# A change to a kernel

A Trainium2 kernel in raw Bass. Each change is traced through the code before it is run; then its result is given, and at the end why.

## The inputs

From the reference program:

~~~python
D_MODEL = 1024
BATCH = 1
SEQ = 512
DEPTH = 1
DEC_BATCH = 8
DEC_SEQ = 8
PAST_LEN = 2048
PAGE_SIZE = 128
R_HEAD_DIM = 64
R_HEADS = D_MODEL // (2 * R_HEAD_DIM)
R_WIDTH = R_HEADS * R_HEAD_DIM
DECAY_LORA = 64
AAA_LORA = 64
GATE_LORA = 128
LNX_EPS = 64e-5
F_HEAD_DIM = 64
F_HEADS = D_MODEL // (2 * F_HEAD_DIM)
F_WIDTH = F_HEADS * F_HEAD_DIM
Q_BLOCK = 128
N_EXPERTS = 64
TOP_K = 6
N_GROUPS = 8
TOPK_GROUPS = 4
EXPERT_FF = 256
SHARED_FF = 256
ROUTED_SCALE = 2.5
NORM_EPS = 1e-6
OFF_R = 0
OFF_K = OFF_R + R_WIDTH
OFF_V = OFF_K + R_WIDTH
OFF_WLO = OFF_V + R_WIDTH
OFF_ALO = OFF_WLO + DECAY_LORA
OFF_GLO = OFF_ALO + AAA_LORA
R_COLS = OFF_GLO + GATE_LORA
OFF_FQ = R_COLS
OFF_FK = OFF_FQ + F_WIDTH
OFF_FV = OFF_FK + F_WIDTH
OFF_FF = OFF_FV + F_WIDTH
OFF_GR = OFF_FF + F_HEADS
OFF_GF = OFF_GR + D_MODEL
IN_COLS = OFF_GF + D_MODEL
kernel_name = 'rwkv7_fox_moe_adaln_step'
F32 = jnp.float32
~~~

The reference program's inputs, by name, type and shape:

~~~text
x_prompt: float32 [1, 512, 1024]
x_sample: float32 [8, 8, 1024]
c_prompt: float32 [1, 1024]
c_sample: float32 [8, 1024]
cache_k: float32 [160, 128, 8, 64]
cache_v: float32 [160, 128, 8, 64]
cache_logf: float32 [160, 128, 8]
page_table: int32 [8, 16]
state_wkv: float32 [8, 8, 64, 64]
state_shift: float32 [8, 1024]
w_ada: float32 [1024, 6144]
b_ada: float32 [6144]
norm1_g: float32 [1024]
w_in: float32 [1024, 5384]
mu_shift: float32 [1792]
w0: float32 [512]
w_w2: float32 [64, 512]
a0: float32 [512]
w_a2: float32 [64, 512]
w_g2: float32 [128, 512]
k_k: float32 [512]
k_a: float32 [512]
r_k: float32 [8, 64]
lnx_w: float32 [512]
lnx_b: float32 [512]
b_f: float32 [8]
w_br_r: float32 [512, 1024]
w_br_f: float32 [512, 1024]
w_out: float32 [1024, 1024]
norm2_g: float32 [1024]
w_router: float32 [1024, 64]
e_bias: float32 [64]
w_exp_gate: float32 [64, 1024, 256]
w_exp_up: float32 [64, 1024, 256]
w_exp_down: float32 [64, 256, 1024]
w_sh_gate: float32 [1024, 256]
w_sh_up: float32 [1024, 256]
w_sh_down: float32 [256, 1024]
normf_g: float32 [1024]
~~~

## The kernel

This version passes the check below. Parts that the changes do not touch are left out, as marked.

~~~python
from contextlib import ExitStack
import numpy as np
import concourse.bass as bass
from concourse import mybir
ALU = mybir.AluOpType
ACT = mybir.ActivationFunctionType
AX = mybir.AxisListType
F32 = mybir.dt.float32
I32 = mybir.dt.int32
U32 = mybir.dt.uint32
D = 1024
DC = D // 128
NP_ = 512
NB = 8
NS = 8
NSM = NB * NS
NT = NP_ + NSM
NTP = NP_ // 128
NTT = NTP + 1
# ... lines 20 to 30 left out
NE = 64
TOPK = 6
EFF = 256
ROUTED_SCALE = 2.5
# ... lines 35 to 41 stand in the diff
       'state_wkv', 'state_shift', 'w_ada', 'b_ada', 'norm1_g', 'w_in', 'mu_shift', 'w0', 'w_w2', 'a0', 'w_a2',
       'w_g2', 'k_k', 'k_a', 'r_k', 'lnx_w', 'lnx_b', 'b_f', 'w_br_r', 'w_br_f', 'w_out', 'norm2_g', 'w_router',
       'e_bias', 'w_exp_gate', 'w_exp_up', 'w_exp_down', 'w_sh_gate', 'w_sh_up', 'w_sh_down', 'normf_g']
OUTS = [('y_prompt', (1, NP_, D)), ('y_sample', (NB, NS, D)), ('k_prompt', (1, NP_, H, HD)),
# ... lines 46 to 50 left out
def build(nc, t, o):
    ctx = ExitStack()
    with ctx:
        ARENA = 53100
        arena = ctx.enter_context(nc.sbuf_tensor("arena", [128, ARENA], F32))
        psum = ctx.enter_context(nc.psum_tensor("psum", [128, 8, 512], F32))
        def view(off, *dims):
            n = int(np.prod(dims))
            assert off + n <= ARENA, (off, dims)
            a = arena[:, off:off + n]
            if len(dims) == 2:
                a = a.rearrange("p (a b) -> p a b", a=dims[0])
            elif len(dims) == 3:
                a = a.rearrange("p (a b c) -> p a b c", a=dims[0], b=dims[1])
            return a
# ... lines 66 to 70 left out
        def sem(name):
            return ctx.enter_context(nc.semaphore(name))
        def scratch(name, shape, dt=F32):
            return nc.dram_tensor(name, shape, dt).ap()
        ident, ones = take(128), take(128)
# ... lines 76 to 89 left out
        ss, rstd = take(8), take(8)
# ... lines 91 to 106 left out
        small0 = at[0]
# ... lines 108 to 162 left out
        x1 = view(QKV0, NTT, D)
        bc2 = view(PM0, 3, 2, D)
        h2 = view(small0 + 2 * 2304, NTT, D)
        h2D = scratch("h2D", (NT, D))
# ... lines 167 to 172 left out
        def route(*dims):
            a = view(rt[0], *dims)
            rt[0] += int(np.prod(dims))
            assert rt[0] <= PM0 + RCH * NT
            return a
        score, biased, masked = route(NTT, NE), route(NTT, NE), route(NTT, NE)
        top8, gtop, gscore, gmask, gpen = route(NTT, 8, 8), route(NTT, 8), route(NTT, 8), route(NTT, 8), route(NTT, 8)
        gidx_u, gidx = route(NTT * 8).bitcast(U32).rearrange("p (a b) -> p a b", a=NTT), route(NTT, 8)
        geq = route(NTT, 8, 4)
        etop, eidx_u, eidx = route(NTT, 8), route(NTT * 8).bitcast(U32).rearrange("p (a b) -> p a b", a=NTT), route(NTT, 8)
        onehot, prod = route(NTT, TOPK, NE), route(NTT, TOPK, NE)
        chosen, rank, over = route(NTT, NE), route(NTT, NE), route(NTT, NE)
# ... lines 185 to 203 stand in the diff
        sile, acte, acteT = [[view(PM0 + 2048 + 256 * (2 * j + k), 256) for k in range(2)] for j in range(3)]
        acteT = [a.rearrange("p (c s) -> p c s", c=2) for a in acteT]
        ykb = [view(ring0 + 6144 * k, TOPK, D) for k in range(2)]
        g2b, nfb = view(small0 + 9728, 2, D), view(small0 + 9728 + 2048, D)
        rho, khat, vT = PM[:, 0:NPAIR], PM[:, NPAIR:2 * NPAIR], PM[:, 2 * NPAIR:3 * NPAIR]
        modD = scratch("modD", (NB + 1, 6 * D))
# ... lines 210 to 230 left out
        sq1, ms1, sqrt1, h_ready = sem("sq1"), sem("ms1"), sem("sqrt1"), sem("h_ready")
        tr1, ev1 = sem("tr1"), sem("ev1")
# ... lines 233 to 258 left out
        sc_out, nw_ps, nw_out = sem("sc_out"), sem("nw_ps"), sem("nw_out")
        vq_mm, ot_ps, yf_out = sem("vq_mm"), sem("ot_ps"), sem("yf_out")
        br_landed, mg_ps, mg_sg, mg_out = sem("br_landed"), sem("mg_ps"), sem("mg_sg"), sem("mg_out")
# ... lines 262 to 267 stand in the diff
        hx_v = sem("hx_v")
        y_a = sem("y_a")
        y_stored, idx_g, idx_s = [sem(f"y_stored{k}") for k in range(2)], sem("idx_g"), sem("idx_s")
# ... lines 271 to 277 stand in the diff
            return 14 * i + 2 * m + g + 1
        def lvp(i, m, g):
            return 12 * i + 2 * (m - 1) + g + 1
# ... lines 281 to 287 left out
        def _(sp):
            def load(dst, src, s):
                sp.dma_start(dst, src).then_inc(s, 16)
            def store(dst, src, s=out_sem):
                sp.dma_start(dst, src).then_inc(s, 16)
            load(cT[:, 0, :], t['c_prompt'].rearrange("b (p c) -> p (b c)", c=DC), c_landed)
            load(cT[:, 1:NB + 1, :], t['c_sample'].rearrange("b (p c) -> p b c", c=DC), c_landed)
            def weights(n):
                kind, j = blocks[n]
# ... lines 297 to 300 left out
                if kind == "ada":
                    src = t['w_ada'].rearrange("(p c) n -> p c n", c=DC)[:, :, 512 * j:512 * j + 512]
                elif kind == "in":
                    a, b = in_cols[j]
                    slot = slot[:, :, 0:b - a]
                    src = t['w_in'].rearrange("(p c) n -> p c n", c=DC)[:, :, a:b]
                elif kind == "gate":
                    src = t['w_in'].rearrange("(p c) n -> p c n", c=DC)[:, :, j:j + 512]
                elif kind == "out":
                    src = t['w_out'].rearrange("(c p) n -> p c n", p=128)[:, :, 512 * j:512 * j + 512]
                elif kind == "shared":
                    slot = slot.rearrange("p c n -> p (c n)")
                    load(slot[:, 0:2048].rearrange("p (c n) -> p c n", c=DC), t['w_sh_gate'].rearrange("(p c) n -> p c n", c=DC), w_landed[n % 3])
                    slot, src = slot[:, 2048:4096].rearrange("p (c n) -> p c n", c=DC), t['w_sh_up'].rearrange("(p c) n -> p c n", c=DC)
                elif kind == "down":
                    slot = slot.rearrange("p c n -> p (c n)")
                    load(slot[:, 2048:2560].rearrange("p (c n) -> p c n", c=DC), t['w_router'].rearrange("(p c) n -> p c n", c=DC), w_landed[n % 3])
                    slot, src = slot[:, 0:2048].rearrange("p (c n) -> p c n", c=2), t['w_sh_down'].rearrange("(p c) n -> p c n", c=2)
# ... lines 319 to 340 left out
            sp.wait_ge(h_ready, NTP)
            store(o['shift_prompt'], x_all[127:128, NTP - 1, :], shift_out)
            sp.wait_ge(h_ready, NTT)
# ... lines 344 to 372 left out
            for p in range(NPAIR):
                for half in range(2):
                    sp.wait_ge(w_out_, 2 + 2 * p + half)
# ... lines 376 to 420 left out
            for k, j in enumerate((2, 3, 4)):
                load(bc2[:, k, 0, :], modD[0:1, j * D:j * D + D].broadcast_to([128, D]), bc_landed)
                for b in range(NB):
                    load(bc2[8 * b:8 * b + 8, k, 1, :],
                         modD[b + 1:b + 2, j * D:j * D + D].broadcast_to([8, D]), bc_landed)
            for n in range(25, 28):
                weights(n)
            for i in range(NTT):
                sp.wait_ge(h_ready, 5 + i + 1)
                store(h2D[128 * i:128 * i + tile_rows(i)], h2[0:tile_rows(i), i, :], mod_stored)
            load(ebias, t['e_bias'].rearrange("(a n) -> a n", a=1).broadcast_to([128, NE]), eb_landed)
# ... lines 432 to 441 stand in the diff
            def load_gate_up(e, u):
                for k, name in enumerate(('w_exp_gate', 'w_exp_up')):
# ... lines 444 to 450 stand in the diff
                e = expert(u, u)
                load_gate_up(e, u)
                load_down(e, u)
            with sp.Fori(0, rest + 2, 2) as i:
# ... lines 455 to 460 left out
            sp.wait_ge(sd_out, 5 + rest + 4)
# ... lines 462 to 465 left out
            for u in range(2):
                sp.wait_ge(y_stored[u], (rest + 4) * 8)
            for i in range(NTT):
# ... lines 469 to 472 left out
                if i >= 1:
                    sp.wait_ge(h_ready, 10 + i)
                    store(o['y_prompt'][0, 128 * (i - 1):128 * i], x1[:, i - 1, :])
            sp.wait_ge(h_ready, 10 + NTT)
# ... lines 477 to 479 left out
        def _(pool):
            params = [(mu_c, 'mu_shift'), (w0c, 'w0'), (a0c, 'a0'), (kkc, 'k_k'), (kac, 'k_a'), (rkc, 'r_k'),
                      (lwc, 'lnx_w'), (lbc, 'lnx_b')]
            for dst, name in params:
                src = t[name] if name != 'r_k' else t[name].rearrange("h d -> (h d)")
                pool.dma_start(dst, src.rearrange("(c p) -> p c", p=128)).then_inc(par_landed, 16)
# ... lines 486 to 488 left out
            def then(ins):
                n[0] += 1
                ins.then_inc(order_pool, 1)
                pool.wait_ge(order_pool, n[0])
# ... lines 493 to 516 left out
            for i in range(NTT):
                T = tile_rows(i)
                for m in range(levels(i)):
                    for g in range(2):
# ... lines 521 to 528 left out
                        pool.tensor_tensor(ML[g][0:T, :, 0:T], AT[0:T, 4 * g:4 * g + 4, 0:T],
                                           level[0:T, m, 0:T].unsqueeze(1).broadcast_to([T, 4, T]), ALU.mult).then_inc(ml_done, 1)
            pool.wait_ge(pg_ids, 16)
            pool.wait_ge(yr_done, NPAIR)
            pool.indirect_dma_start(lf_pages.rearrange("g s h -> g (s h)"), None, t['cache_logf'].rearrange("n s h -> n (s h)"),
                                    bass.IndirectOffsetOnAxis(page_ids, 0)).then_inc(lf_landed, 16)
            pool.wait_ge(h_ready, 5 + NTT)
            then(pool.iota(iota64, [[1, NE]], base=0, channel_multiplier=0, allow_small_or_imprecise_dtypes=True))
            then(pool.iota(iota_p, [[1, 1]], base=0, channel_multiplier=1, allow_small_or_imprecise_dtypes=True))
            then(pool.iota(payload.rearrange("p (i k a) -> p i k a", i=NTT, k=TOPK)[:, :, :, 0:1], [[128, NTT], [0, TOPK], [0, 1]], base=0,
# ... lines 539 to 544 stand in the diff
            pool.memset(fill, NOWHERE).then_inc(pool_route, 1)
            pool.wait_ge(slot_filled, 16)
# ... lines 547 to 555 stand in the diff
            then(pool.memset(hg[1], 0.0))
# ... lines 557 to 585 stand in the diff
            n = [0]
            def then(ins):
                n[0] += 1
                ins.then_inc(order_act, 1)
                act.wait_ge(order_act, n[0])
            signalled = {at_ex.name: 32}
            def done(ins, s):
                signalled[s.name] = signalled.get(s.name, 0) + 1
                ins.then_inc(s, 1)
                act.wait_ge(s, signalled[s.name])
# ... lines 596 to 603 left out
            act.activation(rstd, rstd, ACT.Sqrt).then_inc(sqrt1, 1)
            for i in range(NTT + 1):
                T = tile_rows(i) if i < NTT else NB
                for half in range(2):
                    act.wait_ge(tr1, 2 * i + half + 1)
                    src = psum[:, 2 + 2 * (i % 2) + half, 0:4 * T].rearrange("p (c s) -> p c s", c=4)
                    dst = hT[:, 4 * half:4 * half + 4, :]
                    act.activation(dst[:, :, 128 * i:128 * i + T] if i < NTT else dst[:, :, NT:], src, ACT.Copy).then_inc(ev1, 1)
            act.wait_ge(shift_out, 16 * (NB + 1))
            act.wait_ge(dve_const, 1)
            for m in range(RCH + 2 * NPAIR):
                act.wait_ge(pj_ps, m + 1)
                a, b = psum[:, 2 * (m % 3), :], psum[:, 2 * (m % 3) + 1, 0:NCOL - NP_]
                if m < RCH:
# ... lines 618 to 623 left out
                    act.activation(rs[:, :, 0], b[:, NSM:], ACT.Copy).then_inc(pj_out, 1)
                else:
# ... lines 626 to 628 left out
                    act.activation(dst[:, k, NP_:], b[:, 0:NSM], ACT.Copy, scale=scale).then_inc(pj_out, 1)
# ... lines 630 to 640 left out
            for q in range(3 * NPAIR):
                act.wait_ge(lora_ps, q + 1)
                p, k = q // 3, q % 3
                for a, b, bank in ((0, NP_, 2 * (q % 3)), (NP_, NT, 2 * (q % 3) + 1)):
                    src = psum[:, bank, 0:b - a]
# ... lines 646 to 668 left out
            for i in range(NTT):
                T = tile_rows(i)
                for p in range(NPAIR):
                    act.wait_ge(tm_ps, 4 * i + p + 1)
                    act.activation(TM[0:T, p].rearrange("s a b -> s (a b)"), psum[0:T, p % 2, 0:384], ACT.Copy).then_inc(tm_out, 1)
                for m in range(1, levels(i)):
                    for g in range(2):
# ... lines 676 to 678 left out
                        act.activation(TP[g][0:T, :, 0:T], psum[0:T, 4 + g, :].rearrange("s (h t) -> s h t", h=4)[:, :, 0:T],
                                       ACT.Copy).then_inc(p_out, 1)
# ... lines 681 to 696 left out
            for q in range(1 + 2 * NPAIR):
                act.wait_ge(w_ps, q + 1)
                dst = prompt_state if q == 0 else (KK if q % 2 else AA)[0:HD, (q - 1) // 2, 0:512]
                act.activation(dst, psum[0:HD, 6 + q % 2, :], ACT.Copy).then_inc(w_out_, 1)
# ... lines 701 to 708 left out
            for j in range(NTP * H):
# ... lines 710 to 715 left out
                if j >= 1:
# ... lines 717 to 720 left out
                    act.activation(PTb[(j - 1) % 2][:, 0:kw], psum[:, 2 + (j - 1) % 2, 0:kw], ACT.Copy).then_inc(at_pt, 1)
            act.wait_ge(at_tp, NTP * H)
            act.activation(PTb[1], psum[:, 3, :], ACT.Copy).then_inc(at_pt, 1)
            def evacuate_keys(q):
                for j in range(4 * q, 4 * q + 4, 2):
# ... lines 726 to 728 left out
                    act.activation(KTb[0], psum[:, 0, :], ACT.Copy).then_inc(kte[0], 1)
            act.wait_ge(x_ps, H)
            for b in range(NB + 1):
# ... lines 732 to 741 left out
                if b >= 1:
                    for m in range(3):
# ... lines 744 to 747 left out
                        act.activation(PTs[(b - 1) % 2].rearrange("s a b -> s (a b)")[0:r, 512 * m:512 * m + w],
                                       psum[0:r, 5 + (3 * (b - 1) + m) % 2, 0:w], ACT.Copy).then_inc(at_pt, 1)
# ... lines 750 to 772 left out
            act.activation(rstd, rstd, ACT.Sqrt).then_inc(sqrt1, 1)
            for i in range(NTT):
                T = tile_rows(i)
                for half in range(2):
                    act.wait_ge(tr1, 12 + 2 * i + half + 1)
                    src = psum[:, 2 * (i % 2) + half, 0:4 * T].rearrange("p (c s) -> p c s", c=4)
                    act.activation(hT[:, 4 * half:4 * half + 4, 128 * i:128 * i + T], src, ACT.Copy).then_inc(ev1, 1)
            act.wait_ge(pool_route, 1)
            for i in range(NTT):
                T = tile_rows(i)
                act.wait_ge(lg_ps, i + 1)
                act.activation(score[0:T, i, :], psum[0:T, 6 + i % 2, 0:NE], ACT.Sigmoid).then_inc(f_act, 1)
            for i in range(NTT):
                T = tile_rows(i)
                act.wait_ge(sg_ps, i + 1)
                if i >= 2:
                    act.wait_ge(sg_mul, i - 1)
                act.activation(sil_s[i % 2][0:T], psum[0:T, 4 + i % 2, 0:EFF], ACT.Silu).then_inc(sg_act, 1)
                act.wait_ge(sg_tr, i + 1)
                if i >= 2:
                    act.wait_ge(sd_ps, i - 1)
                act.activation(actT_s[i % 2][:, :, 0:T], psum[:, 6, 0:2 * T].rearrange("p (c s) -> p c s", c=2), ACT.Copy).then_inc(sg_at, 1)
            def turned_rows(item, u, first=False):
# ... lines 796 to 817 stand in the diff
            silu(0, 0, True)
            turned_rows(1, 1, True)
            silu(1, 1, True)
# ... lines 821 to 842 left out
            for i in range(NTT):
# ... lines 844 to 847 left out
                act.activation(rstd[0:r, i:i + 1], rstd[0:r, i:i + 1], ACT.Sqrt).then_inc(sqrt1, 1)
        @block.vector
        def _(dve):
            n = [0]
            def then(ins):
                n[0] += 1
                ins.then_inc(order_dve, 1)
                dve.wait_ge(order_dve, n[0])
            signalled = {h_ready.name: NTT, at_oe.name: 16, lf_done.name: 1}
            def done(ins, s):
                signalled[s.name] = signalled.get(s.name, 0) + 1
                ins.then_inc(s, 1)
                dve.wait_ge(s, signalled[s.name])
# ... lines 861 to 900 left out
            dve.tensor_scalar(rstd, ss, 1.0 / D, EPS, ALU.mult, ALU.add).then_inc(ms1, 1)
# ... lines 902 to 904 left out
            for i in range(NTT):
                r, kind = tile_rows(i), i // NTP
                x = x_all[0:r, i, :]
                then(dve.scalar_tensor_tensor(x, x, rstd[0:r, i:i + 1], bcast[0:r, kind, 1, :], ALU.mult, ALU.mult))
                dve.tensor_tensor(x, x, bcast[0:r, kind, 0, :], ALU.add).then_inc(h_ready, 1)
# ... lines 910 to 970 left out
            for i in range(NTT):
                T = tile_rows(i)
# ... lines 973 to 978 left out
                for m in range(levels(i)):
                    for g in range(2):
# ... lines 981 to 988 left out
                        if m < levels(i) - 1:
                            for k in range(2):
                                dst = TIg[g][0:T, 2 * k:2 * k + 2, :, 0:T]
                                src = psum[0:T, (6, 0)[g] + k, :].rearrange("s (h a t) -> s h a t", h=2, a=2)[:, :, :, 0:T]
# ... lines 993 to 1119 left out
            for half in range(2):
                for i in range(NTT):
                    r, kind, q = tile_rows(i), i // NTP, NTT * half + i
                    dve.wait_ge(xo_ps, q + 1)
                    c = slice(512 * half, 512 * half + 512)
                    then(dve.tensor_tensor(xo_tmp[0:r], psum[0:r, q % 4, :], bc2[0:r, 0, kind, c], ALU.mult))
                    done(dve.tensor_tensor(x1[0:r, i, c], x1[0:r, i, c], xo_tmp[0:r], ALU.add), x1_done)
            dve.wait_ge(sq1, 5 + NTT)
            dve.tensor_scalar(rstd, ss, 1.0 / D, EPS, ALU.mult, ALU.add).then_inc(ms1, 1)
            dve.wait_ge(sqrt1, 1 + 1)
# ... lines 1130 to 1137 stand in the diff
                if i >= 2:
                    dve.wait_ge(sg_tr, i - 1)
                dve.tensor_tensor(act_s[i % 2][0:T], sil_s[i % 2][0:T], psum[0:T, 4 + i % 2, EFF:2 * EFF], ALU.mult).then_inc(sg_mul, 1)
# ... lines 1141 to 1145 left out
                dve.tensor_copy(h2[0:T, i, 512:], psum[0:T, 1 + 2 * (i % 2), :]).then_inc(sd_out, 1)
# ... lines 1147 to 1174 left out
            done(dve.tensor_tensor(chosen, chosen, valid[:, 0:NTT].unsqueeze(2).broadcast_to([128, NTT, NE]), ALU.mult), chosen_done)
            then(dve.tensor_tensor(prod, onehot, score.unsqueeze(2).broadcast_to([128, NTT, TOPK, NE]), ALU.mult))
            then(dve.tensor_reduce(wsel, prod, AX.X, ALU.add))
            then(dve.tensor_reduce(wsum[:, 0:NTT], wsel, AX.X, ALU.add))
            then(dve.reciprocal(wsum[:, 0:NTT], wsum[:, 0:NTT]))
            then(dve.tensor_scalar(wsum[:, 0:NTT], wsum[:, 0:NTT], ROUTED_SCALE, None, ALU.mult))
            then(dve.tensor_tensor(wsel, wsel, wsum[:, 0:NTT].unsqueeze(2).broadcast_to([128, NTT, TOPK]), ALU.mult))
# ... lines 1182 to 1224 stand in the diff
            turned_rows(1, 1, True)
            product(1, 1, True)
            turned_rows(2, 0)
# ... lines 1228 to 1243 left out
            for i in range(NTT):
                r, kind = tile_rows(i), i // NTP
# ... lines 1246 to 1255 left out
                dve.tensor_scalar(rstd[0:r, i:i + 1], ss[0:r, i:i + 1], 1.0 / D, EPS, ALU.mult, ALU.add).then_inc(ms1, 1)
                dve.wait_ge(sqrt1, 2 + i + 1)
                then(dve.reciprocal(rstd[0:r, i:i + 1], rstd[0:r, i:i + 1]))
                dve.scalar_tensor_tensor(x, x, rstd[0:r, i:i + 1], nfb[0:r], ALU.mult, ALU.mult).then_inc(h_ready, 1)
        @block.tensor
        def _(pe):
# ... lines 1262 to 1273 left out
            for i in range(NTT + 1):
                T = tile_rows(i) if i < NTT else NB
                if i < NTT:
                    pe.wait_ge(h_ready, i + 1)
                if i >= 2:
                    pe.wait_ge(ev1, 2 * (i - 1))
                for c in range(DC):
                    src = x_all[0:T, i, c::DC] if i < NTT else sstate[:, c::DC]
# ... lines 1282 to 1284 left out
            pe.wait_ge(ev1, 2 * (NTT + 1))
# ... lines 1286 to 1350 left out
            for i in range(NTT):
                T = tile_rows(i)
# ... lines 1353 to 1478 left out
            for q in range(1 + 2 * NPAIR):
# ... lines 1480 to 1483 left out
                for k in range(4):
                    p = (q - 1) // 2
                    b = 4 * ((q - 1) % 2) + k
                    src = Sst[:, k, :] if q == 0 else rho[:, p, 64 * b:64 * b + 64]
# ... lines 1488 to 1552 left out
            def sample_scores(b):
# ... lines 1554 to 1574 left out
                pe.matmul(dst, ident[0:64, 0:64], neg_new[0:64, b, :], start=False, stop=True).then_inc(nw_ps, 1)
# ... lines 1576 to 1639 left out
            for i in range(NTT):
                T = tile_rows(i)
                pe.wait_ge(h_ready, 5 + i + 1)
# ... lines 1643 to 1649 stand in the diff
            w, wd = landed(26).rearrange("p c n -> p (c n)"), landed(27).rearrange("p c n -> p (c n)")
            for i in range(NTT):
                T = tile_rows(i)
                if i >= 2:
                    pe.wait_ge(f_act, 2 + i - 1)
                for c in range(DC):
                    ins = pe.matmul(psum[0:T, 6 + i % 2, 0:NE], hT[:, c, 128 * i:128 * i + T], wd[:, 2048 + NE * c:2048 + NE * c + NE],
# ... lines 1657 to 1659 left out
            for i in range(NTT):
                T = tile_rows(i)
                if i >= 2:
                    pe.wait_ge(sg_mul, i - 1)
# ... lines 1664 to 1668 left out
                pe.wait_ge(sg_mul, i + 1)
                if i >= 1:
                    pe.wait_ge(sg_at, i)
# ... lines 1672 to 1674 left out
                pe.wait_ge(sg_at, i + 1)
                if i >= 2:
                    pe.wait_ge(sd_out, i - 1)
# ... lines 1678 to 1682 left out
            pe.wait_ge(sd_out, NTT)
# ... lines 1684 to 1690 left out
            for i in range(NTT):
                ins = pe.matmul(psum[:, 1, 0:NE], ones, chosen[:, i, :], start=(i == 0), stop=(i == NTT - 1))
            ins.then_inc(rk_ps, 1)
            def turn_rows(item, u, landed, first=False):
                pe.wait_ge(hg_landed[u], landed)
# ... lines 1696 to 1703 stand in the diff
                pe.wait_ge(hx_v, item + 1)
# ... lines 1705 to 1721 stand in the diff
                pe.wait_ge(dn_landed[u], landed)
# ... lines 1723 to 1732 stand in the diff
            turn_rows(0, 0, 16, True)
            gate_up(0, 0, 32, True)
            turn_rows(1, 1, 16)
            gate_up(1, 1, 32, True)
# ... lines 1737 to 1756 left out
    arrays, ins, outs = {}, {}, {}
# ... lines 1758 to 1760 left out
        ins[name] = nc.dram_tensor(f"in_{name}", a.shape, _mybir.dt.from_np(a.dtype), kind="ExternalInput").ap()
# ... lines 1762 to 1766 left out
~~~

## The check

Each version is built for the chip and then run in the instruction-level simulator with its race detector on. The run must end, and the outputs must be finite and agree with the reference within bounds. A version can fail by a data race, a semaphore race, a deadlock, NaN or inf, wrong values, a read of memory that it has not written, or a refusal by the build. The simulator fills memory that was never written with NaN and refuses most reads of bytes that still belong to an earlier tile. The race detector takes semaphore waits and drains, with what follows from them, as order. Queue order serves between TensorE's matmuls and transposes, except in the row-tile case below; on another engine it does not order a compute instruction's write after an earlier compute instruction's read, whatever the distance. It also counts as data races, when nothing orders them, two engines on one PSUM bank and 32-partition quadrant, reads included; two matmuls from different row tiles of one tiling mode into one bank and quadrant; and two Pool instructions in which different Q7 cores both read or both write the same 16 partitions, the cores being counted from each operand's start partition. A wait on an engine's compute instruction covers its earlier compute instructions. Most reads of SBUF or PSUM bytes last written under another tensor's name are refused, padding included.

## Change 1, to the kernel above

~~~diff
--- before.py
+++ after.py
@@ -35,7 +35,7 @@
 EPS = 1e-6
 LNX_EPS = 64e-5
 DECAY_MAX = float(np.exp(-0.5))
-MAXI = NE + (NT * TOPK) // 128 + 3
+NITER = NE // 2 + (NT * TOPK) // 128 + 3
 NOWHERE = 100000
 BIG = 1e30
 INS = ['x_prompt', 'x_sample', 'c_prompt', 'c_sample', 'cache_k', 'cache_v', 'cache_logf', 'page_table',
@@ -185,19 +185,25 @@
         count, ntile, tile_end, tile_start, cmp_i = route(NE), route(NE), route(NE), route(NE), route(NE)
         wsum, valid, iota64, ebias = route(8), route(8), route(NE), route(NE)
         posf = route(NTT, TOPK)
-        item_f, item_i, n_i, iota_p = route(1), route(1).bitcast(I32), route(1).bitcast(I32), route(1)
-        fill = route(2 * MAXI).bitcast(I32)
+        item_f, item_i, n_i, iota_p = route(2), route(2).bitcast(I32), route(1).bitcast(I32), route(1)
+        half_p = route(1)
+        fill = route(3 * NITER).bitcast(I32)
+        key, top_key = route(NE), route(8)
+        wide, inv_width, width_rows = route(NE), route(NE), route(NE)
+        sel2, nt2, end2, start2 = route(2, NE), route(2, NE), route(2, NE), route(2, NE)
         keep = small0 + 3000
         wsel = view(keep, NTT, TOPK)
         pos_i = view(keep + 30, NTT * TOPK).bitcast(I32)
         payload = view(keep + 60, NTT * TOPK * 2).bitcast(I32)
-        slots = view(keep + 120, 2 * MAXI).bitcast(I32)
-        g_idx, s_idx = [view(keep + 320 + 2 * k, 1).bitcast(I32) for k in range(2)], [view(keep + 324 + 2 * k, 1).bitcast(I32) for k in range(2)]
-        slotD = scratch("slotD", (128 * MAXI, 2), I32)
+        slots = [view(keep + 120 + 2 * NITER * k, 2 * NITER).bitcast(I32) for k in range(2)]
+        g_idx, s_idx = [view(keep + 400 + 2 * k, 1).bitcast(I32) for k in range(2)], [view(keep + 404 + 2 * k, 1).bitcast(I32) for k in range(2)]
+        slotD = scratch("slotD", (192 * NITER, 2), I32)
         itemD = scratch("itemD", (1, 136), I32)
         ykD = scratch("ykD", (NT * TOPK, D))
         hg = [view(CONST + 1024 * k, D) for k in range(2)]
         hgT = [view(CONST + 2048 + 1024 * k, DC, 128) for k in range(2)]
+        h2p = view(small0, D)
+        hgT_n = hgT[1].rearrange("p c s -> p (c s)")[:, 0:512].rearrange("p (c s) -> p c s", c=4)
         wgu = [view(ring0 + 6144 * k, 2, DC, EFF) for k in range(2)]
         wdn = [view(ring0 + 6144 * k + 4096, 2, D) for k in range(2)]
         ye = [view(PM0 + 1024 * k, D) for k in range(2)]
@@ -262,6 +268,7 @@
         xo_ps, x1_done = sem("xo_ps"), sem("x1_done")
         sg_ps, sg_act, sg_mul, sg_tr, sg_at, sd_ps, sd_out = sem("sg_ps"), sem("sg_act"), sem("sg_mul"), sem("sg_tr"), sem("sg_at"), sem("sd_ps"), sem("sd_out")
         lg_ps, chosen_done, slots_in, tables, slot_filled = sem("lg_ps"), sem("chosen_done"), sem("slots_in"), sem("tables"), sem("slot_filled")
+        slots_wide = sem("slots_wide")
         eb_landed, slot_set, slots_landed, items_stored, pool_route = sem("eb_landed"), sem("slot_set"), sem("slots_landed"), sem("items_stored"), sem("pool_route")
         hg_landed = [sem(f"hg_landed{k}") for k in range(2)]
         gu_landed, dn_landed = [sem(f"gu_landed{k}") for k in range(2)], [sem(f"dn_landed{k}") for k in range(2)]
@@ -271,7 +278,7 @@
         yk_landed = [sem(f"yk_landed{k}") for k in range(2)]
         def n_items(eng):
             eng.wait_ge(items_stored, 32)
-            return eng.value_load(itemD[0:1, 128:129], min_val=24, max_val=(NT * TOPK + 127 * NE) // 128 - 4)
+            return eng.value_load(itemD[0:1, 128:129], min_val=2 * ((NT * TOPK) // 128) - 4, max_val=2 * (NE // 2 + (NT * TOPK) // 128) - 4)
         def levels(i):
             return 7 if i < NTP else 3
         def lv(i, m, g):
@@ -432,10 +439,12 @@
             sp.wait_ge(pool_route, 1)
             store(slotD.rearrange("(p i) k -> p (i k)", p=128), fill, slot_filled)
             sp.wait_ge(tables, 1)
-            store(itemD[0:1, 0:128].rearrange("a p -> p a"), item_i, items_stored)
+            store(itemD[0:1, 0:128].rearrange("a (j u) -> (a j) u", u=2), item_i[0:64], items_stored)
             store(itemD[0:1, 128:129], n_i[0:1, :], items_stored)
             sp.wait_ge(slot_set, 16 * NTT * TOPK)
-            load(slots, slotD.rearrange("(p i) k -> p (i k)", p=128), slots_landed)
+            load(slots[0], slotD[0:128 * NITER].rearrange("(p i) k -> p (i k)", p=128), slots_landed)
+            for k in range(2):
+                load(slots[1][64 * k:64 * k + 64], slotD[128 * NITER:].rearrange("(p i) k -> p (i k)", p=64), slots_landed)
             def expert(item, u):
                 e = sp.value_load(itemD[0:1, bass.ds(item, 1)], min_val=0, max_val=NE - 1)
                 return e
@@ -444,7 +453,11 @@
                     load(wgu[u][:, k:k + 1].rearrange("p a c n -> p a (c n)"),
                          t[name][bass.ds(e, 1)].rearrange("e (p c) n -> p e (c n)", c=DC), gu_landed[u])
             def load_down(e, u):
-                load(wdn[u].rearrange("p c n -> p (c n)").unsqueeze(1), t['w_exp_down'][bass.ds(e, 1)].rearrange("e (p c) n -> p e (c n)", c=2), dn_landed[u])
+                src = t['w_exp_down'][bass.ds(e, 1)]
+                if u == 0:
+                    load(wdn[0].rearrange("p c n -> p (c n)").unsqueeze(1), src.rearrange("e (p c) n -> p e (c n)", c=2), dn_landed[0])
+                else:
+                    load(wdn[1].unsqueeze(1), src.rearrange("e (c p) n -> p e c n", c=2), dn_landed[1])
             sp.wait_ge(sd_ps, NTT)
             rest = n_items(sp)
             for u in range(2):
@@ -539,6 +552,8 @@
                            channel_multiplier=1))
             then(pool.iota(payload.rearrange("p (i k a) -> p i k a", i=NTT, k=TOPK)[:, :, :, 1:2], [[128 * TOPK, NTT], [1, TOPK], [0, 1]], base=0,
                            channel_multiplier=TOPK))
+            then(pool.memset(half_p[0:64], 0.0))
+            then(pool.memset(half_p[64:128], 1.0))
             then(pool.memset(valid, 1.0))
             then(pool.memset(valid[64:128, NTP:NTP + 1], 0.0))
             then(pool.memset(score.rearrange("p a b -> p (a b)"), 0.5))
@@ -547,9 +562,10 @@
             pool.wait_ge(slots_in, 1)
             for k in range(NTT * TOPK):
                 pool.indirect_dma_start(slotD, bass.IndirectOffsetOnAxis(pos_i[:, k:k + 1], 0), payload[:, 2 * k:2 * k + 2], None,
-                                        bounds_check=128 * MAXI - 1, oob_is_err=False).then_inc(slot_set, 16)
+                                        bounds_check=192 * NITER - 1, oob_is_err=False).then_inc(slot_set, 16)
             rest = n_items(pool)
-            pool.wait_ge(slots_landed, 16)
+            pool.wait_ge(slots_landed, 48)
+            pool.wait_ge(slots_wide, 1)
             pool.wait_ge(sg_ps, NTT)
             pool.wait_ge(lg_ps, NTT)
             then(pool.memset(hg[0], 0.0))
@@ -557,29 +573,39 @@
             def gather(item, u, first=False):
                 if not first:
                     pool.wait_ge(tr1, 22 + item - 1)
-                pool.tensor_copy(g_idx[u], slots[:, bass.ds(item * 2, 1)]).then_inc(idx_g, 1)
+                pool.tensor_copy(g_idx[u], slots[u][:, bass.ds(item - u, 1)]).then_inc(idx_g, 1)
                 pool.wait_ge(idx_g, item + 1)
-                pool.indirect_dma_start(hg[u], None, h2D, bass.IndirectOffsetOnAxis(g_idx[u], 0),
-                                        bounds_check=item + (NT - 1), oob_is_err=False).then_inc(hg_landed[u], 16)
+                if u == 0:
+                    pool.indirect_dma_start(hg[0], None, h2D, bass.IndirectOffsetOnAxis(g_idx[0], 0),
+                                            bounds_check=item + (NT - 1), oob_is_err=False).then_inc(hg_landed[0], 16)
+                else:
+                    pool.indirect_dma_start(hg[1][:, 0:512], None, h2D.rearrange("t (s d) -> (t s) d", s=2), bass.IndirectOffsetOnAxis(g_idx[1], 0),
+                                            bounds_check=item + (2 * NT - 1), oob_is_err=False).then_inc(hg_landed[1], 16)
             def scatter(item, u, stored):
                 if stored is not None:
                     pool.wait_ge(y_stored[u], stored)
-                pool.tensor_copy(s_idx[u], slots[:, bass.ds(item * 2 + 1, 1)]).then_inc(idx_s, 1)
+                pool.tensor_copy(s_idx[u], slots[u][:, bass.ds(item - u + 1, 1)]).then_inc(idx_s, 1)
                 pool.wait_ge(idx_s, item + 1)
                 pool.wait_ge(y_a, item + 1)
                 pool.wait_ge(sd_out, 5 + item + 1)
-                pool.indirect_dma_start(ykD, bass.IndirectOffsetOnAxis(s_idx[u], 0), ye[u], None,
-                                        bounds_check=item + (NT * TOPK - 1), oob_is_err=False).then_inc(y_stored[u], 16)
+                if u == 0:
+                    pool.indirect_dma_start(ykD, bass.IndirectOffsetOnAxis(s_idx[0], 0), ye[0], None,
+                                            bounds_check=item + (NT * TOPK - 1), oob_is_err=False).then_inc(y_stored[0], 16)
+                else:
+                    pool.indirect_dma_start(ykD.rearrange("t (s d) -> (t s) d", s=2), bass.IndirectOffsetOnAxis(s_idx[1], 0), ye[1][:, 0:512], None,
+                                            bounds_check=item + (2 * NT * TOPK - 1), oob_is_err=False).then_inc(y_stored[1], 16)
             gather(0, 0, True)
             gather(1, 1, True)
             gather(2, 0)
+            gather(3, 1)
+            gather(4, 0)
             scatter(0, 0, None)
-            gather(3, 1)
+            gather(5, 1)
             scatter(1, 1, None)
             with pool.Fori(2, rest + 4, 2) as i:
-                gather(i + 2, 0)
+                gather(i + 4, 0)
                 scatter(i, 0, i * 8)
-                gather(i + 3, 1)
+                gather(i + 5, 1)
                 scatter(i + 1, 1, i * 8)
         @block.scalar
         def _(act):
@@ -796,22 +822,28 @@
                 act.wait_ge(tr1, 22 + item + 1)
                 if not first:
                     act.wait_ge(sg_ps, 5 + item - 1)
-                act.activation(hgT[u][:, 0:4, :].rearrange("p c s -> p (c s)"), psum[:, 0, :], ACT.Copy).then_inc(ev1, 1)
+                if u == 0:
+                    act.activation(hgT[0][:, 0:4, :].rearrange("p c s -> p (c s)"), psum[:, 0, :], ACT.Copy).then_inc(ev1, 1)
+                else:
+                    act.activation(hgT_n[:, 0:2, :].rearrange("p c s -> p (c s)"), psum[:, 0, 0:256], ACT.Copy).then_inc(ev1, 1)
             def silu(item, u, first=False):
                 act.wait_ge(sg_ps, 5 + item + 1)
                 if not first:
                     act.wait_ge(sg_mul, 5 + item - 1)
-                act.activation(sile[u], psum[:, 2 + u, 0:EFF], ACT.Silu).then_inc(sg_act, 1)
+                f = EFF if u == 0 else EFF // 2
+                act.activation(sile[u][:, 0:f], psum[:, 2 + u, 0:f], ACT.Silu).then_inc(sg_act, 1)
             def turned_act(item, u, first=False):
                 act.wait_ge(sg_tr, 5 + item + 1)
                 if not first:
                     act.wait_ge(sd_ps, 5 + item - 1)
-                act.activation(acteT[u].rearrange("p c s -> p (c s)"), psum[:, 4, 0:256], ACT.Copy).then_inc(sg_at, 1)
+                n = 256 if u == 0 else 128
+                act.activation(acteT[u].rearrange("p c s -> p (c s)")[:, 0:n], psum[:, 4, 0:n], ACT.Copy).then_inc(sg_at, 1)
             def expert_out(item, u, stored=None):
                 act.wait_ge(sd_ps, 5 + item + 1)
                 if stored is not None:
                     act.wait_ge(y_stored[u], stored)
-                act.activation(ye[u][:, 0:512], psum[:, 5, :], ACT.Copy).then_inc(y_a, 1)
+                n = 128 if u == 0 else 64
+                act.activation(ye[u][0:n, 0:512], psum[0:n, 5, :], ACT.Copy).then_inc(y_a, 1)
             rest = n_items(act)
             act.wait_ge(f_act, 2 + NTT)
             turned_rows(0, 0, True)
@@ -1130,8 +1162,10 @@
             then(dve.reciprocal(rstd, rstd))
             for i in range(NTT):
                 r, kind = tile_rows(i), i // NTP
-                then(dve.scalar_tensor_tensor(h2[0:r, i, :], x1[0:r, i, :], rstd[0:r, i:i + 1], bc2[0:r, 2, kind, :], ALU.mult, ALU.mult))
-                done(dve.tensor_tensor(h2[0:r, i, :], h2[0:r, i, :], bc2[0:r, 1, kind, :], ALU.add), h_ready)
+                then(dve.scalar_tensor_tensor(h2p[0:r], x1[0:r, i, :], rstd[0:r, i:i + 1], bc2[0:r, 2, kind, :], ALU.mult, ALU.mult))
+                done(dve.tensor_tensor(h2[0:r, i, :].rearrange("t (s p c) -> t p s c", s=2, c=4),
+                                       h2p[0:r].rearrange("t (p s c) -> t p s c", s=2, c=4),
+                                       bc2[0:r, 1, kind, :].rearrange("t (p s c) -> t p s c", s=2, c=4), ALU.add), h_ready)
             for i in range(NTT):
                 T = tile_rows(i)
                 dve.wait_ge(sg_act, i + 1)
@@ -1182,43 +1216,71 @@
             dve.wait_ge(rk_ps, 4 + 2)
             then(dve.tensor_copy(count, psum[:, 1, 0:NE]))
             then(dve.tensor_copy(rank, psum[:, 0, 0:NTT * NE].rearrange("p (i e) -> p i e", i=NTT)))
-            then(dve.tensor_scalar(ntile, count, 0.0, None, ALU.is_gt))
+            then(dve.scalar_tensor_tensor(key, count, float(NE), iota64, ALU.mult, ALU.subtract))
+            then(dve.tensor_copy(cmp_i, key))
+            for m in range(NE // 16):
+                then(dve.max(top_key, cmp_i))
+                if m < NE // 16 - 1:
+                    then(dve.match_replace(cmp_i, top_key, cmp_i, -BIG))
+            then(dve.tensor_scalar(sel2[:, 0, :], key, top_key[:, 7:8], None, ALU.is_ge))
+            then(dve.tensor_scalar(sel2[:, 1, :], sel2[:, 0, :], -1.0, 1.0, ALU.mult, ALU.add))
+            then(dve.tensor_scalar(inv_width, sel2[:, 1, :], 1.0 / 128, 1.0 / 128, ALU.mult, ALU.add))
+            then(dve.tensor_scalar(width_rows, sel2[:, 0, :], 64.0 * NITER, 64.0 * NITER, ALU.mult, ALU.add))
+            then(dve.tensor_tensor(wide, count, inv_width, ALU.mult))
+            then(dve.tensor_scalar(ntile, wide, 0.0, None, ALU.is_gt))
             for m in range(1, 5):
-                then(dve.scalar_tensor_tensor(ntile, count, 128.0 * m, ntile, ALU.is_gt, ALU.add))
-            then(dve.tensor_tensor_scan(tile_end, ones[:, 0:NE], ntile, 0.0, ALU.mult, ALU.add))
-            then(dve.tensor_tensor(tile_start, tile_end, ntile, ALU.subtract))
-            then(dve.tensor_scalar(cmp_i, tile_end, iota_p, None, ALU.is_le))
-            then(dve.tensor_reduce(item_f, cmp_i, AX.X, ALU.add))
+                then(dve.scalar_tensor_tensor(ntile, wide, float(m), ntile, ALU.is_gt, ALU.add))
+            then(dve.tensor_tensor(nt2, sel2, ntile.unsqueeze(1).broadcast_to([128, 2, NE]), ALU.mult))
+            for k in range(2):
+                ins = dve.tensor_tensor_scan(end2[:, k, :], ones[:, 0:NE], nt2[:, k, :], 0.0, ALU.mult, ALU.add)
+            then(ins)
+            for k in range(2):
+                then(dve.tensor_scalar(cmp_i, end2[:, k, :], iota_p, None, ALU.is_le))
+                then(dve.tensor_reduce(item_f[:, k:k + 1], cmp_i, AX.X, ALU.add))
             then(dve.tensor_scalar(item_i, item_f, float(NE - 1), None, ALU.min))
-            then(dve.tensor_scalar(cmp_i, iota64, 2.0, tile_end[:, NE - 1:NE], ALU.mult, ALU.is_lt))
-            then(dve.tensor_reduce(item_f, cmp_i, AX.X, ALU.add))
-            done(dve.tensor_scalar(n_i, item_f, -2.0, 2.0, ALU.add, ALU.mult), tables)
-            then(dve.tensor_scalar(over, rank, 128.0, None, ALU.is_ge))
+            then(dve.tensor_tensor(item_f[:, 0:1], end2[:, 0, NE - 1:NE], end2[:, 1, NE - 1:NE], ALU.max))
+            done(dve.tensor_scalar(n_i, item_f[:, 0:1], -2.0, 2.0, ALU.add, ALU.mult), tables)
+            then(dve.tensor_tensor(start2, end2, nt2, ALU.subtract))
+            then(dve.tensor_scalar(start2[:, 1, :], start2[:, 1, :], 128.0 * NITER, None, ALU.add))
+            then(dve.tensor_tensor(start2, start2, sel2, ALU.mult))
+            then(dve.tensor_tensor(tile_start, start2[:, 0, :], start2[:, 1, :], ALU.add))
+            then(dve.tensor_tensor(rank, rank, inv_width.unsqueeze(1).broadcast_to([128, NTT, NE]), ALU.mult))
+            then(dve.tensor_scalar(over, rank, 1.0, None, ALU.is_ge))
             for m in range(2, 5):
-                then(dve.scalar_tensor_tensor(over, rank, 128.0 * m, over, ALU.is_ge, ALU.add))
-            then(dve.scalar_tensor_tensor(rank, over, -128.0, rank, ALU.mult, ALU.add))
+                then(dve.scalar_tensor_tensor(over, rank, float(m), over, ALU.is_ge, ALU.add))
+            then(dve.tensor_tensor(rank, rank, over, ALU.subtract))
             then(dve.tensor_tensor(over, over, tile_start.unsqueeze(1).broadcast_to([128, NTT, NE]), ALU.add))
-            then(dve.scalar_tensor_tensor(rank, rank, float(MAXI), over, ALU.mult, ALU.add))
+            then(dve.tensor_tensor(rank, rank, width_rows.unsqueeze(1).broadcast_to([128, NTT, NE]), ALU.mult))
+            then(dve.tensor_tensor(rank, rank, over, ALU.add))
             then(dve.tensor_tensor(prod, onehot, rank.unsqueeze(2).broadcast_to([128, NTT, TOPK, NE]), ALU.mult))
             then(dve.tensor_reduce(posf, prod, AX.X, ALU.add))
             then(dve.tensor_scalar(valid, valid, -1.0, -float(NOWHERE), ALU.add, ALU.mult))
             done(dve.tensor_tensor(pos_i.rearrange("p (i k) -> p i k", i=NTT), posf,
                                    valid[:, 0:NTT].unsqueeze(2).broadcast_to([128, NTT, TOPK]), ALU.add), slots_in)
+            dve.wait_ge(slots_landed, 48)
+            dve.scalar_tensor_tensor(slots[1], slots[1], 2.0, half_p.broadcast_to([128, 2 * NITER]), ALU.mult, ALU.add).then_inc(slots_wide, 1)
             def turned_rows(item, u, first=False):
                 dve.wait_ge(tr1, 22 + item + 1)
                 if not first:
                     dve.wait_ge(sg_ps, 5 + item - 1)
-                dve.tensor_copy(hgT[u][:, 4:8, :].rearrange("p c s -> p (c s)"), psum[:, 1, :]).then_inc(hx_v, 1)
+                if u == 0:
+                    dve.tensor_copy(hgT[0][:, 4:8, :].rearrange("p c s -> p (c s)"), psum[:, 1, :]).then_inc(hx_v, 1)
+                else:
+                    dve.tensor_copy(hgT_n[:, 2:4, :].rearrange("p c s -> p (c s)"), psum[:, 1, 0:256]).then_inc(hx_v, 1)
             def product(item, u, first=False):
                 dve.wait_ge(sg_act, 5 + item + 1)
                 if not first:
                     dve.wait_ge(sg_tr, 5 + item - 1)
-                dve.tensor_tensor(acte[u], sile[u], psum[:, 2 + u, EFF:2 * EFF], ALU.mult).then_inc(sg_mul, 1)
+                f = EFF if u == 0 else EFF // 2
+                dve.tensor_tensor(acte[u][:, 0:f], sile[u][:, 0:f], psum[:, 2 + u, f:2 * f], ALU.mult).then_inc(sg_mul, 1)
             def expert_out(item, u, stored=None):
                 dve.wait_ge(sd_ps, 5 + item + 1)
                 if stored is not None:
                     dve.wait_ge(y_stored[u], stored)
-                dve.tensor_copy(ye[u][:, 512:], psum[:, 6, :]).then_inc(sd_out, 1)
+                if u == 0:
+                    dve.tensor_copy(ye[0][:, 512:], psum[:, 6, :]).then_inc(sd_out, 1)
+                else:
+                    dve.tensor_copy(ye[1][64:128, 0:512], psum[64:128, 6, :]).then_inc(sd_out, 1)
             rest = n_items(dve)
             turned_rows(0, 0, True)
             product(0, 0, True)
@@ -1643,7 +1705,7 @@
                 if i >= 2:
                     pe.wait_ge(ev1, 12 + 2 * (i - 1))
                 for c in range(DC):
-                    ins = pe.transpose(psum[:, 2 * (i % 2) + c // 4, T * (c % 4):T * (c % 4) + T], h2[0:T, i, c::DC], ident[0:T, 0:T])
+                    ins = pe.transpose(psum[:, 2 * (i % 2) + c // 4, T * (c % 4):T * (c % 4) + T], h2[0:T, i, 512 * (c // 4) + c % 4:512 * (c // 4) + 512:4], ident[0:T, 0:T])
                     if c % 4 == 3:
                         ins.then_inc(tr1, 1)
             pe.wait_ge(ev1, 12 + 2 * NTT)
@@ -1696,8 +1758,12 @@
                 if not first:
                     pe.wait_ge(ev1, 22 + item)
                     pe.wait_ge(hx_v, item)
-                for c in range(DC):
-                    ins = pe.transpose(psum[:, c // 4, 128 * (c % 4):128 * (c % 4) + 128], hg[u][:, c::DC], ident)
+                if u == 0:
+                    for c in range(DC):
+                        ins = pe.transpose(psum[:, c // 4, 128 * (c % 4):128 * (c % 4) + 128], hg[0][:, 512 * (c // 4) + c % 4:512 * (c // 4) + 512:4], ident)
+                else:
+                    for c in range(4):
+                        ins = pe.transpose(psum[:, c // 2, 128 * (c % 2):128 * (c % 2) + 128], hg[1][:, c:512:4], ident)
                 ins.then_inc(tr1, 1)
             def gate_up(item, u, landed, first=False):
                 pe.wait_ge(ev1, 22 + item + 1)
@@ -1705,17 +1771,27 @@
                 pe.wait_ge(gu_landed[u], landed)
                 if not first:
                     pe.wait_ge(sg_mul, 5 + item - 1)
-                for k in range(2):
+                if u == 0:
+                    for k in range(2):
+                        for c in range(DC):
+                            ins = pe.matmul(psum[:, 2, EFF * k:EFF * k + EFF], hgT[0][:, c, :], wgu[0][:, k, c, :],
+                                            start=(c == 0), stop=(c == DC - 1))
+                else:
                     for c in range(DC):
-                        ins = pe.matmul(psum[:, 2 + u, EFF * k:EFF * k + EFF], hgT[u][:, c, :], wgu[u][:, k, c, :],
-                                        start=(c == 0), stop=(c == DC - 1))
+                        for g in range(2):
+                            ins = pe.matmul(psum[64 * g:64 * g + 64, 3, 0:EFF].rearrange("s (k f) -> s k f", k=2),
+                                            hgT_n[:, c % 4, 64 * (c // 4):64 * (c // 4) + 64], wgu[1][:, :, c, 128 * g:128 * g + 128],
+                                            start=(c == 0), stop=(c == DC - 1))
                 ins.then_inc(sg_ps, 1)
             def turn_act(item, u, first=False):
                 pe.wait_ge(sg_mul, 5 + item + 1)
                 if not first:
                     pe.wait_ge(sg_at, 5 + item)
-                for c in range(2):
-                    ins = pe.transpose(psum[:, 4, 128 * c:128 * c + 128], acte[u][:, c::2], ident)
+                if u == 0:
+                    for c in range(2):
+                        ins = pe.transpose(psum[:, 4, 128 * c:128 * c + 128], acte[0][:, c::2], ident)
+                else:
+                    ins = pe.transpose(psum[:, 4, 0:128], acte[1][:, 0:128], ident)
                 ins.then_inc(sg_tr, 1)
             def down(item, u, landed, first=False):
                 pe.wait_ge(sg_at, 5 + item + 1)
@@ -1723,10 +1799,17 @@
                 if not first:
                     pe.wait_ge(y_a, item)
                     pe.wait_ge(sd_out, 5 + item)
-                for half in range(2):
+                if u == 0:
+                    for half in range(2):
+                        for c in range(2):
+                            ins = pe.matmul(psum[:, 5 + half, :], acteT[0][:, c, :], wdn[0][:, c, 512 * half:512 * half + 512],
+                                            start=(c == 0), stop=(c == 1))
+                else:
+                    act_n = acteT[1].rearrange("p c s -> p (c s)")
                     for c in range(2):
-                        ins = pe.matmul(psum[:, 5 + half, :], acteT[u][:, c, :], wdn[u][:, c, 512 * half:512 * half + 512],
-                                        start=(c == 0), stop=(c == 1))
+                        for g in range(2):
+                            ins = pe.matmul(psum[64 * g:64 * g + 64, 5 + g, :], act_n[:, 64 * c:64 * c + 64], wdn[1][:, c, 512 * g:512 * g + 512],
+                                            start=(c == 0), stop=(c == 1))
                 ins.then_inc(sd_ps, 1)
             rest = n_items(pe)
             pe.wait_ge(slots_in, 1)
~~~

### Trace

1. Hunks in order.
 - `MAXI` becomes `NITER` = 32 + 27 + 3 = 62.
 - The route area gains `half_p`, `key`, `top_key`, `wide`, `inv_width`, `width_rows` and four `(2, NE)` tables. `slots` becomes two views. `h2p` and `hgT_n` are new names for old bytes.
 - A new semaphore `slots_wide` appears, and the `n_items` bounds become 50 and 114.
 - SP stores `item_i` as 64 by 2, loads `slots` with three DMAs, and lays `wdn[1]` out as `(c p)`.
 - Pool sets `half_p`, waits for `slots_landed` 48, gathers half rows for u=1, and runs gathers two items further ahead.
 - ACT, DVE and PE get a 64-row form for u=1. DVE also permutes `h2` and builds new tables.

2. Does the route area fit? In words:
 - score to masked 960; top8 and the four small ones 480; gidx pair 80; geq 160; etop group 120.
 - onehot and prod 3840; chosen, rank, over 960; count group 320; wsum, valid, iota64, ebias 144; posf 30.
 - item group 6; half_p 1; fill 186; key and top_key 72; three widths 192; four pairs 512.
 The sum is 8063 words. If RCH is 1792/128 = 14, the room from PM0 is 14·576 = 8064. The line setting `rt[0]` is left out. With a start at PM0 it fits by one word. `slots` ends at keep+368, before 400, and keep+408 = small0+3408 is below `h2` at small0+4608.

3. Permutation of `h2`. Column d = 8p+4s+c goes to 512s+4p+c. The transpose reads `512 * (c // 4) + c % 4 :: 4`, which gives partition p the element 8p+c, matching weights laid out `(p c)`. `h2p` is reused each i, and `then`/`done` order write, read and next write. The other users of small0's first words are left out.

4. Tables. `key` = 64·count − e is distinct per expert. Four `max` rounds with three replacements give the 32nd largest in `top_key[:, 7:8]`, so 32 experts are wide. A narrow expert has at most 3456/33 = 104 rows, hence 2 tiles of 64. `inv_width` is 1/128 or 1/64, both exact. (rank − over)·`width_rows` is row·62, and narrow positions start at 128·62. The largest position is below 11904, exact in fp32. The two scans share one `then`, and its wait covers the earlier scan.

5. Bounds on N = max(wide tiles, narrow tiles). With fewer than 32 used experts all rows are wide, so N ≥ 27. Otherwise N ≥ 32. The upper end is 32 + 27 = 59. So rest = 2N−4 lies in 50..114, as `min_val` and `max_val` say. `itemD` position 2j+u comes from `item_i[j, u]`, which is the right order.

6. Slots. `fill` gives 128·186 integers, exactly 192·62·2. The two half loads place the narrow list on both partition halves, and three loads make 48. DVE waits for 48, computes 2·slot + half (at most 200001, exact), and increments `slots_wide`. Pool waits for that. The values above the bound are still skipped. `item - u` is 2j, the token column, and the next column is the output row.

7. Narrow compute.
 - Transposing `hg[1][:, c:512:4]` gives columns 0:64 from half 0 and 64:128 from half 1, so `hgT_n[:, c % 4, 64 * (c // 4)...]` is chunk c.
 - Gate and up for columns 128g..128g+127 land on partitions 64g of bank 3. These are column tiles, not row tiles. A first matmul clears only its quadrants, as the Trainium skill's PSUM page states for trn2, so the interleaved groups do not disturb each other.
 - `acte[1]` transposed has f = 128c+p at columns 64c, matching `wdn[1]` in `(c p)`.
 - The down outputs go to bank 5 partitions 0:64 and bank 6 partitions 64:128. ACT and DVE copy one each, on the same partitions in and out. The `(t s) d` scatter is consistent.

8. Steady-state order on Pool. `gather(item)` waits `tr1 >= 22 + item - 1`, so items 0..item−2 have been transposed. `gather(5)` needs item 3. At i=2, `gather(6)` needs item 4 before `scatter(2)`. An `expert_out` of item 3 needs only `scatter(1)`, already issued, so the middle trips can advance. `g_idx[u]` and `hg[u]` are reused only after the transpose of item−2. No race appears here.

9. Last trip. The loop `pool.Fori(2, rest + 4, 2)` ends at i = rest+2 = 2N−2.
 - Old: `gather(i + 2)` and `gather(i + 3)` are items 2N and 2N+1, the last waiting `tr1 >= 22 + 2N`, so items 0..2N−1 suffice.
 - New: `gather(i + 4)` is item 2N+2 and waits 22 + 2N + 1, which needs item 2N transposed. `gather(i + 5)` is item 2N+3 and waits 22 + 2N + 2, which needs item 2N+1 transposed.
 The slot columns exist: j = N+1 ≤ 60 < 62.

10. Does PE transpose items 2N and 2N+1? Real items number 2N. SP's prologue covers 0 and 1, and its `sp.Fori(0, rest + 2, 2)` makes N−1 trips, so with two items each the weights run to 2N−1. `sd_out` ends at 5 + rest + 4 and `y_stored[u]` at (rest+4)·8 = 16N, confirming 2N. PE's tail is left out and no hunk touches it. Its prologue pairs `turn_rows` with `gate_up`, and DVE's shows `turned_rows(2, 0)` right after `product(1, 1, True)`, a lead of one. A lead of one on 2N items ends at item 2N at most, giving `tr1` = 22 + 2N + 1. The last wait asks for one more. With N=32, the gather of item 67 asks for 88, and transposes through item 64 give 87.

11. If so, Pool stops before `scatter(2N-1)`, `y_stored[1]` stays at 16(N−1), and SP's final `y_stored` wait never ends. Only a PE tail that already transposed through 2N+1 would save it, and that tail is not printed.

12. Weighing. Arithmetic, layouts, bounds and narrow operands close. The moved gather lead meets a wait beyond the visible item count on the last trip, on every schedule. The forecast is a hang at the end of the expert loop, with doubt left by the unprinted PE tail.

Verdict before the run: it deadlocks (chance of passing: 38 in 100).

### Result

The version deadlocked.

~~~text
DeadlockException: Deadlock detected!
simulate(): machine quiescent with 15 timeline(s) still parked — deadlock:
  The program has branches, so an instruction said to be still to come may never run.
  Core 0: PL is stuck at I-14981 (FusedRegOps, just before kernel.py:576): tr1 (Sem120) is 87 and must be >= 88. Everything found on this core that adds to i
~~~

## Trying a fix

Steps 9 to 11 found this fault: Pool waits for `tr1` 88 at 87, the figures step 10 gives for item 67 with N = 32. The message is cut after "adds to i". The repair tried here ends gathers at 2N+1 while keeping the longer lead and every scatter.

~~~diff
--- before.py
+++ after.py
@@ -603,9 +603,11 @@
             gather(5, 1)
             scatter(1, 1, None)
-            with pool.Fori(2, rest + 4, 2) as i:
+            with pool.Fori(2, rest + 2, 2) as i:
                 gather(i + 4, 0)
                 scatter(i, 0, i * 8)
                 gather(i + 5, 1)
                 scatter(i + 1, 1, i * 8)
+            scatter(rest + 2, 0, (rest + 2) * 8)
+            scatter(rest + 3, 1, (rest + 2) * 8)
         @block.scalar
         def _(act):
~~~

The last trip is now i = 2N-4. It gathers 2N and 2N+1, whose waits of 86 and 87 at N = 32 are met; the item total equals the old one. Two scatters after the loop finish 2N-2 and 2N-1, so `y_stored` reaches 16N. Their column starts stay within 124. The risks are register expressions built from `rest` outside a loop, and a value or race fault that the deadlock hid. Chance of passing: 82 in 100.

The patched version passed the check.

The pass confirms that the shorter loop and the two scatters after it let Pool finish; the patched version was not run on a chip. The patch cures the fault and gives up no overlap for real items, since only the gathers of 2N+2 and 2N+3 go. The forecast's "waits of 86 and 87" is false: at N = 32, `22 + item - 1` gives 85 and 86 for items 64 and 65.

## Why change 1 failed

A wait above the last value that its semaphore reaches never returns; the rule comes from the code and the message. Before the change the last trip gathered only `i + 2` and `i + 3`, so its final `tr1` wait stayed at 22+2N, within reach. A chip would hang as well, since the Trainium skill's page on debugging hangs names unsatisfiable semaphore waits as a cause.

The trace in hindsight. The trace's forecast was right. Step 9 decided it, with step 10's count. Step 10 rested on the left-out end of the TensorE program, inferring a lead of one from DVE's `turned_rows(2, 0)`; the deadlock, with `tr1` at 87, settles that doubt. The message does not print N; a wait for 88 is the last trip's final gather only at N = 32, and the pass with the shorter loop bears this out. Step 2 assumed the unseen start of `rt[0]`. The patched version passed, which settles under the check, for its inputs, the layouts and narrow operands of steps 3, 4, 6 and 7.

To carry over. When a change makes a software-pipelined loop prefetch further ahead, compute the wait of the last trip's prefetch and compare it with the final value that the consumer gives the semaphore; if the wait is higher, the prefetch waits for items never consumed and can be bounded, for example by ending the loop earlier with the remaining work peeled off.
